# A change to a kernel

A Trainium2 kernel in Tile. Each change is traced through the code before it is run; then its result is given, and at the end why.

## The inputs

From the reference program:

~~~python
D_MODEL = 2048
BATCH = 1
SEQ = 256
DEPTH = 1
GRID_W = 64
HEAD_DIM = 128
N_HEADS = D_MODEL // HEAD_DIM
N_HEADS_NA = N_HEADS // 4
N_HEADS_DIL = N_HEADS - N_HEADS_NA
W_NA = N_HEADS_NA * HEAD_DIM
W_DIL = N_HEADS_DIL * HEAD_DIM
NA_ROWS = 8
NA_COLS = 16
NA_QCOLS = 16
NA_KCOLS = NA_QCOLS + NA_COLS
DIL_PAIRS = ((128, 1), (512, 4), (2048, 16))
D_FF = 5632
PLE_DIM = 256
ROPE_THETA = 10000.0
EPS = 1e-6
NEG = -1e30
kernel_name = "hymba_style_na_dilated_macaron_encoder"
_drawn_inputs = setup_inputs
def setup_inputs(seed: int = 0) -> dict:
    key = jax.random.key(seed)
    ks = jax.random.split(key, 24)
    D = D_MODEL
    f32 = jnp.float32
    def nrm(k, shape, scale):
        return jax.random.normal(k, shape, f32) * scale
    def gain(k):
        return 1.0 + 0.05 * jax.random.normal(k, (DEPTH, D), f32)
    return {
        "x": nrm(ks[0], (BATCH, SEQ, D), 1.0),
        "p": nrm(ks[1], (DEPTH, BATCH, SEQ, PLE_DIM), 1.0),
        "ffn1_pre_g": gain(ks[2]),
        "ffn1_w_gate": nrm(ks[3], (DEPTH, D, D_FF), D ** -0.5),
        "ffn1_w_up": nrm(ks[4], (DEPTH, D, D_FF), D ** -0.5),
        "ffn1_w_down": nrm(ks[5], (DEPTH, D_FF, D), D_FF ** -0.5),
        "ffn1_post_g": gain(ks[6]),
        "mix_pre_g": gain(ks[7]),
        "w_qkv": nrm(ks[8], (DEPTH, D, 3 * D), D ** -0.5),
        "na_rpb": nrm(ks[9], (DEPTH, N_HEADS_NA, 2 * NA_ROWS - 1, 2 * NA_COLS - 1), 0.1),
        "out_g": gain(ks[10]),
        "w_o": nrm(ks[11], (DEPTH, D, D), D ** -0.5),
        "mix_post_g": gain(ks[12]),
        "ffn2_pre_g": gain(ks[13]),
        "ffn2_w_gate": nrm(ks[14], (DEPTH, D, D_FF), D ** -0.5),
        "ffn2_w_up": nrm(ks[15], (DEPTH, D, D_FF), D ** -0.5),
        "ffn2_w_down": nrm(ks[16], (DEPTH, D_FF, D), D_FF ** -0.5),
        "ffn2_post_g": gain(ks[17]),
        "ple_pre_g": gain(ks[18]),
        "w_ple_gate": nrm(ks[19], (DEPTH, D, D), D ** -0.5),
        "w_ple_proj": nrm(ks[20], (DEPTH, PLE_DIM, D), PLE_DIM ** -0.5),
        "ple_post_g": gain(ks[21]),
    }
def setup_inputs(seed=0):
    import zlib
    import numpy as np
    out = dict(_drawn_inputs(seed))
    spreads = {}
    factors = {'ffn2_pre_g': 2.84, 'ffn2_post_g': 4.12, 'ple_pre_g': 18.896, 'ple_post_g': 3.03}
    for name, (base, spread) in spreads.items():
        noise = np.random.default_rng([zlib.crc32(name.encode()), seed]).standard_normal(out[name].shape)
        drawn = base * np.exp(spread * noise) if base else spread * noise
        out[name] = __import__('jax').numpy.asarray(drawn.astype(out[name].dtype))
    for name, factor in factors.items():
        out[name] = (out[name] * factor).astype(out[name].dtype)
    return out
~~~

## The kernel

This version passes the check below.

~~~python
from contextlib import ExitStack
import concourse.bass as bass
import concourse.tile as tile
from concourse import mybir
from concourse.masks import make_identity
from concourse._compat import with_exitstack
F32 = mybir.dt.float32
F32R = mybir.dt.float32r
AF = mybir.ActivationFunctionType
ALU = mybir.AluOpType
AX = mybir.AxisListType
PSUM = bass.MemoryType.PSUM
P = 128
D = 2048
S = 256
NT = S // P
DFF = 5632
PLE = 256
HD = 128
GW = 64
NB = 512
KB = NB // P
EPS = 1e-6
FF_GROUPS = (4, 4, 3)
SUPER = 8
MID = 3
BIG = 3.0e38
@with_exitstack
def encoder_layer(ctx: ExitStack, tc: tile.TileContext, a: dict, out: bass.AP):
    nc = tc.nc
    const = ctx.enter_context(tc.tile_pool(name="const", bufs=1))
    resid = ctx.enter_context(tc.tile_pool(name="resid", bufs=1))
    acts = ctx.enter_context(tc.tile_pool(name="acts", bufs=1))
    wpool = ctx.enter_context(tc.tile_pool(name="wpool", bufs=3))
    gpool = ctx.enter_context(tc.tile_pool(name="gpool", bufs=3))
    work = ctx.enter_context(tc.tile_pool(name="work", bufs=2))
    small = ctx.enter_context(tc.tile_pool(name="small", bufs=4))
    ps_acc = ctx.enter_context(tc.tile_pool(name="ps_acc", bufs=4, space=PSUM))
    ps_tr = ctx.enter_context(tc.tile_pool(name="ps_tr", bufs=2, space=PSUM))
    ps_o = ctx.enter_context(tc.tile_pool(name="ps_o", bufs=2, space=PSUM))
    ident = const.tile([P, P], F32, name="ident")
    make_identity(nc, ident)
    mhalf = const.tile([P, 8], F32, name="mhalf")
    nc.gpsimd.memset(mhalf, -0.5)
    def load_pairs(w, r0, nk, c0, g, piece=4):
        pairs = []
        for k0 in range(0, nk, piece):
            n = min(piece, nk - k0)
            raw = wpool.tile([P, 4, NB], F32, name="raw", bufs=3)
            rows_ = w[r0 + k0 * P : r0 + (k0 + n) * P, c0 : c0 + NB]
            raw_loads.append(nc.sync.dma_start(raw[:, :n], rows_.rearrange("(k p) n -> p k n", p=P)))
            for j in range(0, n, 2):
                wh = wpool.tile([P, 2, NB], F32R, name="wh", bufs=6)
                wl = wpool.tile([P, 2, NB], F32R, name="wl", bufs=6)
                if g is None:
                    nc.scalar.copy(wh, raw[:, j : j + 2])
                    nc.vector.tensor_tensor(wl, raw[:, j : j + 2], wh.bitcast(F32), op=ALU.subtract)
                else:
                    for i in range(2):
                        k = r0 // P + k0 + j + i
                        nc.scalar.activation(wh[:, i], raw[:, j + i], AF.Copy, scale=g[:, k : k + 1])
                        nc.vector.scalar_tensor_tensor(
                            wl[:, i], raw[:, j + i], g[:, k : k + 1], wh[:, i].bitcast(F32),
                            op0=ALU.mult, op1=ALU.subtract,
                        )
                pairs.append((wh, wl))
        return pairs
    later, raw_loads = [], []
    def product(acc, lhs, w, r0, c0, g=None, first=True, last=True, step=SUPER, ahead=None, mid=None, jobs=True):
        nk = len(lhs)
        s0 = 0
        while s0 < nk:
            n = (nk - s0) % step or step
            if ahead is not None:
                ahead()
            pairs = load_pairs(w, r0 + s0 * P, n, c0, g)
            for t in range(NT):
                tok = slice(t * P, (t + 1) * P)
                for k in range(n):
                    if mid is not None and t == NT - 1 and s0 + n == nk and k == n - MID:
                        mid()
                    wh, wl = pairs[k // 2]
                    xh, xl = lhs[s0 + k]
                    lead = first and s0 + k == 0
                    tail = last and s0 + k == nk - 1
                    nc.tensor.matmul(acc[t], xh[:, tok], wh[:, k % 2], start=lead, stop=False)
                    nc.tensor.matmul(acc[t], xl[:, tok], wh[:, k % 2], start=False, stop=False)
                    nc.tensor.matmul(acc[t], xh[:, tok], wl[:, k % 2], start=False, stop=tail)
            s0 += n
            if jobs:
                for job in later:
                    job()
                later.clear()
    def accs(name):
        return [ps_acc.tile([P, NB], F32, name=f"{name}{t}", tag="acc") for t in range(NT)]
    def gain(g, c0, name):
        t = gpool.tile([P, NB], F32, name=name, tag="gain")
        nc.sync.dma_start(t, bass.AP(tensor=g.tensor, offset=g.offset + c0, ap=[[0, P], [1, NB]]))
        return t
    def rsqrt_mean(v, n, scale):
        m = small.tile([P, 1], F32, name="m")
        r = small.tile([P, 1], F32, name="r", bufs=16)
        c = scale * scale
        nc.vector.tensor_reduce(m, v, axis=AX.X, op=ALU.add)
        nc.vector.tensor_scalar(m, m, c / n, c * EPS, op0=ALU.mult, op1=ALU.add)
        nc.gpsimd.tensor_tensor(r, m, mhalf[:, :1], op=ALU.pow)
        return r
    def squares(x, acc_col):
        sq = work.tile([P, NB], F32, name="sq", tag="sq")
        nc.scalar.activation(sq, x, AF.Square, accum_out=acc_col)
    def transposed_split(x, hi, lo, t):
        tr = ps_tr.tile([P, KB, P], F32, name="tr", tag="tr")
        for k in range(KB):
            nc.tensor.transpose(tr[:, k], x[:, k * P : (k + 1) * P], ident)
        tok = slice(t * P, (t + 1) * P)
        nc.scalar.copy(hi[:, :, tok], tr)
        nc.vector.tensor_tensor(lo[:, :, tok], tr, hi[:, :, tok].bitcast(F32), op=ALU.subtract)
    def new_split(pool, name, bufs):
        hi = pool.tile([P, KB, S], F32R, name=f"{name}_h", tag=f"{name}_h", bufs=bufs)
        lo = pool.tile([P, KB, S], F32R, name=f"{name}_l", tag=f"{name}_l", bufs=bufs)
        return hi, lo
    def rows(blocks):
        return [(hi[:, k], lo[:, k]) for hi, lo in blocks for k in range(KB)]
    h = resid.tile([P, NT, D], F32, name="h")
    row_g = const.tile([P, 5, D // P], F32, name="row_g")
    nc.sync.dma_start(row_g, a["row_gT"].rearrange("p (i k) -> p i k", i=5))
    xT = a["xT"].rearrange("(k p) s -> p k s", p=P)
    x_blocks = [new_split(acts, "u", D // NB) for _ in range(D // NB)]
    x_load = iter(range(0, D // P, 2))
    def load_x():
        k = next(x_load)
        hi, lo = (u[:, k % KB : k % KB + 2] for u in x_blocks[k // KB])
        xb = work.tile([P, 2, S], F32, name="xb", tag="hg")
        nc.sync.dma_start(xb, xT[:, k : k + 2])
        nc.scalar.copy(hi, xb)
        nc.vector.tensor_tensor(lo, xb, hi.bitcast(F32), op=ALU.subtract)
    h_load = iter(range(NT))
    def load_h():
        t = next(h_load)
        with tc.issue_after(raw_loads[-1].ins):
            nc.sync.dma_start(h[:, t], a["x"][t * P : (t + 1) * P])
    def prenorm_factor(t):
        ss = small.tile([P, D // NB], F32, name="ssh")
        for b in range(D // NB):
            squares(h[:, t, b * NB : (b + 1) * NB], ss[:, b : b + 1])
        return rsqrt_mean(ss, D, 1.0)
    def residual(fg, ssf, scale, blocks, rs):
        blocks += [new_split(acts, "u", D // NB) for _ in range(D // NB)]
        r = []
        for b0 in range(0, D // NB, 2):
            for t in range(NT):
                if b0 == 0:
                    r.append(rsqrt_mean(ssf[t], D, scale))
                for b in range(b0, b0 + 2):
                    cols = slice(b * NB, (b + 1) * NB)
                    nc.vector.scalar_tensor_tensor(
                        h[:, t, cols], fg[:, t, cols], r[t], h[:, t, cols], op0=ALU.mult, op1=ALU.add
                    )
                    transposed_split(h[:, t, cols], *blocks[b], t)
                yield
        later.append(lambda: rs.extend(prenorm_factor(t) for t in range(NT)))
    def square_sums():
        return [small.tile([P, D // NB], F32, name="ssf") for _ in range(NT)]
    def swiglu(pool, f, ssf, res, blocks, rs, g_pre, w_gate, w_up, w_down, g_post):
        lhs = rows(blocks)
        f0 = 0
        for gi, ng in enumerate(FF_GROUPS):
            hid = []
            for nb in range(f0, f0 + ng):
                gate, up = accs("gate"), accs("up")
                gs = []
                def gate_out():
                    for t in range(NT):
                        s = pool.tile([P, NB], F32, name="sig")
                        nc.scalar.activation(s, gate[t], AF.Sigmoid, scale=rs[t])
                        y = pool.tile([P, NB], F32, name="gs", bufs=3)
                        nc.vector.scalar_tensor_tensor(
                            y, gate[t], rs[t], s, op0=ALU.mult, op1=ALU.mult
                        )
                        gs.append(y)
                if rs is None:
                    product(gate, lhs, w_gate, 0, nb * NB, g=g_pre, step=2, ahead=load_x)
                    product(up, lhs, w_up, 0, nb * NB, g=g_pre, ahead=load_h)
                    rs = [prenorm_factor(t) for t in range(NT)]
                    gate_out()
                else:
                    product(gate, lhs, w_gate, 0, nb * NB, g=g_pre)
                    gate_out()
                    product(up, lhs, w_up, 0, nb * NB, g=g_pre)
                split = new_split(pool, "hid", 4)
                for t in range(NT):
                    y = pool.tile([P, NB], F32, name="hm")
                    nc.vector.scalar_tensor_tensor(y, up[t], rs[t], gs[t], op0=ALU.mult, op1=ALU.mult)
                    later.append(lambda y=y, split=split, t=t: transposed_split(y, *split, t))
                hid.append(split)
            last = gi == len(FF_GROUPS) - 1
            hrows = rows(hid)
            for b in range(D // NB):
                gp = gain(g_post, b * NB, "g_post") if last else None
                acc = accs("down")
                def down_out(t):
                    f_t = f[:, t, b * NB : (b + 1) * NB]
                    if gi == 0:
                        nc.scalar.copy(f_t, acc[t])
                    else:
                        nc.vector.tensor_tensor(f_t, f_t, acc[t], op=ALU.add)
                    if last:
                        squares(f_t, ssf[t][:, b : b + 1])
                        nc.vector.tensor_tensor(f_t, f_t, gp, op=ALU.mult)
                def mid():
                    down_out(0)
                    if last and b == D // NB - 1:
                        next(res)
                product(acc, hrows, w_down, f0 * NB, b * NB, mid=mid)
                down_out(1)
            f0 += ng
    with tc.tile_pool(name="ffn1", bufs=2) as pool:
        f = pool.tile([P, NT, D], F32, name="f", bufs=1)
        ssf, u_blocks, u_rs = square_sums(), [], []
        res = residual(f, ssf, 2.0, u_blocks, u_rs)
        swiglu(
            pool, f, ssf, res, x_blocks, None, row_g[:, 0],
            a["ffn1_w_gate"], a["ffn1_w_up"], a["ffn1_w_down"], a["ffn1_post_g"],
        )
        list(res)
    rs = u_rs
    mix = ctx.enter_context(ExitStack())
    pool = mix.enter_context(tc.tile_pool(name="mix", bufs=1))
    with ExitStack() as att:
        mconst = att.enter_context(tc.tile_pool(name="mconst", bufs=1))
        attn = att.enter_context(tc.tile_pool(name="attn", bufs=1))
        dil_bias = mconst.tile([P, NT, S], F32, name="dil_bias")
        nc.sync.dma_start(dil_bias, a["dil_bias"].rearrange("(t p) k -> p t k", p=P))
        na_mask = attn.tile([P, NT, S], F32, name="na_mask", tag="y", bufs=2)
        nc.sync.dma_start(na_mask, a["na_mask"].rearrange("(t p) k -> p t k", p=P))
        na_bias = mconst.tile([P, NT, 4, S], F32, name="na_bias")
        flip = mconst.tile([P, P], F32, name="flip")
        nc.sync.dma_start(flip, a["flip"])
        rpb = a["rpb_pad"]
        n_h, n_dr, n_dc = rpb.shape
        for t in range(NT):
            for h0 in range(0, n_h, 2):
                raw = attn.tile([P, 2, S], F32, name="na_raw", tag="pr", bufs=2)
                for j in range(2):
                    for i in range(2):
                        r = 2 * t + i
                        src = bass.AP(
                            tensor=rpb.tensor,
                            offset=rpb.offset + ((h0 + j) * n_dr + 7 - r) * n_dc,
                            ap=[[1, GW], [n_dc, S // GW], [1, GW]],
                        )
                        nc.sync.dma_start(
                            raw[i * GW : (i + 1) * GW, j].rearrange("p (a c) -> p a c", c=GW), src
                        )
                tr = ps_tr.tile([P, 2, S], F32, name="tr", tag="tr")
                nc.tensor.matmul(tr, flip, raw, start=True, stop=True)
                for j in range(2):
                    nc.vector.tensor_tensor(na_bias[:, t, h0 + j], tr[:, j], na_mask[:, t], op=ALU.add)
        rope = mconst.tile([P, NT, 2, HD], F32, name="rope")
        nc.sync.dma_start(rope, a["rope"].rearrange("(t p) c d -> p t c d", p=P))
        lhs = rows(u_blocks)
        rq = []
        def query_factor():
            for t in range(NT):
                r = small.tile([P, 1], F32, name="rq", bufs=2)
                nc.vector.tensor_scalar(r, rs[t], HD**-0.5, 0.0, op0=ALU.mult, op1=ALU.add)
                rq.append(r)
        later.append(query_factor)
        def heads_transposed(acc, fac, rotate, name):
            xT_ = attn.tile([P, KB, S], F32, name=name)
            def turn(y, t):
                tr = ps_tr.tile([P, KB, P], F32, name="tr", tag="tr")
                for k in range(KB):
                    nc.tensor.transpose(tr[:, k], y[:, k].rearrange("p a d -> p (a d)"), ident)
                nc.scalar.copy(xT_[:, :, t * P : (t + 1) * P], tr)
            for t in range(NT):
                y = attn.tile([P, KB, 2, HD // 2], F32, name="y", tag="y", bufs=2)
                src = acc[t].rearrange("p (h a d) -> p h a d", a=2, d=HD // 2)
                if rotate:
                    z = work.tile([P, KB, 2, HD // 2], F32, name="z", tag="sq")
                    cos = rope[:, t, 0].unsqueeze(1).broadcast_to([P, KB, HD])
                    nsin = rope[:, t, 1, : HD // 2].unsqueeze(1).broadcast_to([P, KB, HD // 2])
                    sin = rope[:, t, 1, HD // 2 :].unsqueeze(1).broadcast_to([P, KB, HD // 2])
                    nc.vector.scalar_tensor_tensor(
                        y.rearrange("p h a d -> p h (a d)"), acc[t].rearrange("p (h d) -> p h d", d=HD),
                        fac[t], cos, op0=ALU.mult, op1=ALU.mult,
                    )
                    nc.vector.scalar_tensor_tensor(
                        z[:, :, 0], src[:, :, 1], fac[t], nsin, op0=ALU.mult, op1=ALU.mult
                    )
                    nc.vector.scalar_tensor_tensor(
                        z[:, :, 1], src[:, :, 0], fac[t], sin, op0=ALU.mult, op1=ALU.mult
                    )
                    nc.vector.tensor_tensor(y, y, z, op=ALU.add)
                else:
                    nc.scalar.activation(y, src, AF.Copy, scale=fac[t])
                later.append(lambda y=y, t=t: turn(y, t))
            return xT_
        def attend(qT, kT, v, bias, o_split):
            for t in range(NT):
                tok = slice(t * P, (t + 1) * P)
                o = ps_o.tile([P, KB, HD], F32, name="o")
                den = small.tile([P, KB], F32, name="den")
                for h0 in range(0, KB, 2):
                    sc = ps_tr.tile([P, 2, S], F32, name="sc", tag="tr")
                    pr = attn.tile([P, 2, S], F32, name="pr", bufs=2)
                    for j in range(2):
                        hh = h0 + j
                        nc.tensor.matmul(sc[:, j], qT[:, hh, tok], kT[:, hh], start=True, stop=True)
                    for j in range(2):
                        hh = h0 + j
                        sb = attn.tile([P, S], F32, name="sb", bufs=2)
                        nmax = small.tile([P, 1], F32, name="nmax")
                        nc.vector.tensor_tensor_reduce(
                            sb, sc[:, j], bias(t, hh), -1.0, BIG,
                            op0=ALU.add, op1=ALU.min, accum_out=nmax,
                        )
                        nc.scalar.activation(
                            pr[:, j], sb, AF.Exp, bias=nmax, scale=-1.0, accum_out=den[:, hh : hh + 1]
                        )
                    pt = ps_tr.tile([P, 2, NT, P], F32, name="pt", tag="tr")
                    for j in range(2):
                        for kt in range(NT):
                            nc.tensor.transpose(pt[:, j, kt], pr[:, j, kt * P : (kt + 1) * P], ident)
                    pts = attn.tile([P, 2, NT, P], F32, name="pts", bufs=2)
                    nc.scalar.copy(pts, pt)
                    for j in range(2):
                        hh = h0 + j
                        for kt in range(NT):
                            nc.tensor.matmul(
                                o[:, hh], pts[:, j, kt], v[:, kt, hh * HD : (hh + 1) * HD],
                                start=kt == 0, stop=kt == NT - 1,
                            )
                sq = work.tile([P, KB, HD], F32, name="sq", tag="sq")
                nc.scalar.activation(sq, o, AF.Square)
                ss = small.tile([P, KB], F32, name="sso")
                nc.vector.tensor_reduce(ss, sq, axis=AX.X, op=ALU.add)
                d2 = small.tile([P, KB], F32, name="d2")
                nc.vector.scalar_tensor_tensor(d2, den, HD * EPS, den, op0=ALU.mult, op1=ALU.mult)
                nc.vector.tensor_tensor(ss, ss, d2, op=ALU.add)
                nc.vector.tensor_scalar(ss, ss, 1.0 / HD, 0.0, op0=ALU.mult, op1=ALU.add)
                ro = small.tile([P, KB], F32, name="ro")
                nc.gpsimd.tensor_tensor(ro, ss, mhalf[:, :KB], op=ALU.pow)
                on = work.tile([P, KB, HD], F32, name="on", tag="hg")
                nc.vector.tensor_tensor(
                    on, o, ro.unsqueeze(2).broadcast_to([P, KB, HD]), op=ALU.mult
                )
                on = on.rearrange("p h d -> p (h d)")
                later.append(lambda on=on, t=t: transposed_split(on, *o_split, t))
        w_na, w_dil = 4 * HD, 12 * HD
        o_blocks = []
        for g in range(4):
            if g == 0:
                c = (0, w_na, 2 * w_na)
            else:
                c = tuple(3 * w_na + i * w_dil + (g - 1) * NB for i in range(3))
            acc = accs("q")
            product(acc, lhs, a["w_qkv"], 0, c[0], g=row_g[:, 1])
            qT = heads_transposed(acc, rq, g > 0, "qT")
            acc = accs("k")
            product(acc, lhs, a["w_qkv"], 0, c[1], g=row_g[:, 1])
            kT = heads_transposed(acc, rs, g > 0, "kT")
            acc = accs("v")
            product(acc, lhs, a["w_qkv"], 0, c[2], g=row_g[:, 1])
            v = attn.tile([P, NT, NB], F32, name="v")
            for t in range(NT):
                nc.scalar.activation(v[:, t], acc[t], AF.Copy, scale=rs[t])
            o_split = new_split(pool, "hid", 4)
            if g == 0:
                bias = lambda t, hh: na_bias[:, t, hh]
            else:
                bias = lambda t, hh: dil_bias[:, t]
            attend(qT, kT, v, bias, o_split)
            o_blocks.append(o_split)
    lhs = rows(o_blocks)
    pool2 = mix.enter_context(tc.tile_pool(name="mix_f", bufs=1))
    f = pool2.tile([P, NT, D], F32, name="f")
    ssf, u_blocks, rs = square_sums(), [], []
    res = residual(f, ssf, 1.0, u_blocks, rs)
    early = 12
    def mix_out(b, acc, t, gp):
        squares(acc[t], ssf[t][:, b : b + 1])
        nc.vector.tensor_tensor(f[:, t, b * NB : (b + 1) * NB], acc[t], gp, op=ALU.mult)
    started = []
    for b in range(2):
        acc = accs("mo")
        product(acc, lhs[:early], a["w_o"], 0, b * NB, g=row_g[:, 4], last=False, jobs=b > 0)
        started.append(acc)
    for b in range(D // NB):
        gp = gain(a["mix_post_g"], b * NB, "g_post")
        acc = started[b] if b < 2 else accs("mo")
        def mid():
            mix_out(b, acc, 0, gp)
            if b == D // NB - 1:
                next(res)
        k0 = early if b < 2 else 0
        product(acc, lhs[k0:], a["w_o"], k0 * P, b * NB, g=row_g[:, 4], first=k0 == 0, mid=mid)
        mix_out(b, acc, 1, gp)
    list(res)
    mix.close()
    ffn2 = ctx.enter_context(ExitStack())
    f_pool = ffn2.enter_context(tc.tile_pool(name="f2", bufs=1, side="right"))
    p_pool = ctx.enter_context(tc.tile_pool(name="p", bufs=1))
    p_h = p_pool.tile([P, PLE // P, S], F32R, name="p_h")
    p_l = p_pool.tile([P, PLE // P, S], F32R, name="p_l")
    with tc.tile_pool(name="ffn2", bufs=2) as pool:
        pT = pool.tile([P, PLE // P, S], F32, name="pT", tag="hm")
        nc.sync.dma_start(pT, a["pT"].rearrange("(k p) s -> p k s", p=P))
        nc.scalar.copy(p_h, pT)
        nc.vector.tensor_tensor(p_l, pT, p_h.bitcast(F32), op=ALU.subtract)
        f = f_pool.tile([P, NT, D], F32, name="f")
        ssf, ple_blocks, ple_rs = square_sums(), [], []
        res = residual(f, ssf, 2.0, ple_blocks, ple_rs)
        swiglu(
            pool, f, ssf, res, u_blocks, rs, row_g[:, 2],
            a["ffn2_w_gate"], a["ffn2_w_up"], a["ffn2_w_down"], a["ffn2_post_g"],
        )
    pool = ctx.enter_context(tc.tile_pool(name="ple", bufs=1))
    p_rows = [(p_h[:, k], p_l[:, k]) for k in range(PLE // P)]
    pp = []
    for b in range(D // NB):
        acc = accs("pp")
        product(acc, p_rows, a["w_ple_proj"], 0, b * NB)
        for t in range(NT):
            y = pool.tile([P, NB], F32, name="pp", bufs=NT * D // NB)
            nc.scalar.copy(y, acc[t])
            pp.append(y)
    list(res)
    ffn2.close()
    rs = ple_rs
    lhs = rows(ple_blocks)
    z = pool.tile([P, NT, D], F32, name="z")
    ssz = square_sums()
    for b in range(D // NB):
        cols = slice(b * NB, (b + 1) * NB)
        gp = gain(a["ple_post_g"], b * NB, "g_post")
        acc = accs("pg")
        product(acc, lhs, a["w_ple_gate"], 0, b * NB, g=row_g[:, 3])
        for t in range(NT):
            s = pool.tile([P, NB], F32, name="sig", bufs=2)
            nc.scalar.activation(s, acc[t], AF.Sigmoid, scale=rs[t])
            nc.vector.tensor_tensor(s, s, pp[b * NT + t], op=ALU.mult)
            squares(s, ssz[t][:, b : b + 1])
            nc.vector.tensor_tensor(z[:, t, cols], s, gp, op=ALU.mult)
    for t in range(NT):
        r = rsqrt_mean(ssz[t], D, 1.0)
        for b in range(D // NB):
            cols = slice(b * NB, (b + 1) * NB)
            nc.vector.scalar_tensor_tensor(
                z[:, t, cols], z[:, t, cols], r, h[:, t, cols], op0=ALU.mult, op1=ALU.add
            )
            nc.sync.dma_start(out[t * P : (t + 1) * P, cols], z[:, t, cols])
def _shape_constants():
    import numpy as np
    inv = np.float32(10000.0) ** (-np.arange(0, HD, 2, dtype=np.float32) / np.float32(HD))
    ang = np.arange(S, dtype=np.float32)[:, None] * inv.astype(np.float32)[None, :]
    cos, sin = np.cos(ang).astype(np.float32), np.sin(ang).astype(np.float32)
    rope = np.stack([cos, cos, -sin, sin], axis=1).reshape(S, 2, HD)
    i, j = np.arange(S)[:, None], np.arange(S)[None, :]
    count = np.zeros((S, S), np.int64)
    for window, dil in ((128, 1), (512, 4), (2048, 16)):
        reach = window // (2 * dil)
        count += ((i - j) % dil == 0) & (np.abs(i // dil - j // dil) <= reach)
    dil_bias = np.where(count > 0, np.log(np.maximum(count, 1)), -1e30).astype(np.float32)
    qc, kc = np.arange(S)[:, None] % GW, np.arange(S)[None, :] % GW
    q0 = np.clip(qc - 8, 0, GW - 16)
    na_mask = np.where((kc >= q0) & (kc < q0 + 16), 0.0, -1e30).astype(np.float32)
    p = np.arange(P)
    flip = (p[None, :] == (p // GW * GW + GW - 1 - p % GW)[:, None]).astype(np.float32)
    return {"rope": rope, "dil_bias": dil_bias, "na_mask": na_mask, "flip": flip}
_WEIGHTS = [
    "ffn1_w_gate", "ffn1_w_up", "ffn1_w_down", "w_qkv", "w_o",
    "ffn2_w_gate", "ffn2_w_up", "ffn2_w_down", "w_ple_gate", "w_ple_proj",
]
_ROW_GAINS = ["ffn1_pre_g", "mix_pre_g", "ffn2_pre_g", "ple_pre_g", "out_g"]
_GAINS = ["ffn1_post_g", "mix_post_g", "ffn2_post_g", "ple_post_g"]
def kernel(**inputs):
    import numpy as np
    import concourse.bacc as bacc
    from concourse.bass_utils import run_bass_kernel_spmd
    x = np.asarray(inputs["x"])[0]
    arrays = {
        "x": x,
        "xT": x.T,
        "pT": np.asarray(inputs["p"])[0, 0].T,
        "row_gT": np.concatenate(
            [np.asarray(inputs[n])[0].reshape(D // P, P).T for n in _ROW_GAINS], axis=1
        ),
        "rpb_pad": np.pad(np.asarray(inputs["na_rpb"])[0], ((0, 0), (0, 0), (48, 48))),
    }
    for name in _WEIGHTS + _GAINS:
        arrays[name] = np.asarray(inputs[name])[0]
    arrays.update(_shape_constants())
    arrays = {k: np.ascontiguousarray(v) for k, v in arrays.items()}
    nc = bacc.Bacc("TRN2", target_bir_lowering=False, num_devices=1)
    aps = {
        k: nc.dram_tensor(f"in_{k}", v.shape, mybir.dt.from_np(v.dtype), kind="ExternalInput").ap()
        for k, v in arrays.items()
    }
    out = nc.dram_tensor("out", (S, D), F32, kind="ExternalOutput").ap()
    with tile.TileContext(nc) as tc:
        encoder_layer(tc, aps, out)
    r = run_bass_kernel_spmd(nc, [{f"in_{k}": v for k, v in arrays.items()}], core_ids=[0])
    return r.results[0]["out"].reshape(1, S, D)
~~~

## The check

Each version is built for the chip and then run in the instruction-level simulator with its race detector on. The run must end, and the outputs must be finite and agree with the reference within bounds. A version can fail by a data race, a semaphore race, a deadlock, NaN or inf, wrong values, a read of memory that it has not written, or a refusal by the build. The simulator fills memory that was never written with NaN and refuses most reads of bytes that still belong to an earlier tile. Tile gives a tile its slot at its first write; tiles of one tag take their slots in the order in which the code first writes them, while other ready work may be reordered; a deadlock over slots is found when the kernel is built. The race detector takes semaphore waits and drains, with what follows from them, as order. Queue order serves between TensorE's matmuls and transposes, except in the row-tile case below; on another engine it does not order a compute instruction's write after an earlier compute instruction's read, whatever the distance. It also counts as data races, when nothing orders them, two engines on one PSUM bank and 32-partition quadrant, reads included; two matmuls from different row tiles of one tiling mode into one bank and quadrant; and two Pool instructions in which different Q7 cores both read or both write the same 16 partitions, the cores being counted from each operand's start partition. A wait on an engine's compute instruction covers its earlier compute instructions. Most reads of SBUF or PSUM bytes last written under another tensor's name are refused, padding included.

## Change 1, to the kernel above

~~~diff
--- before.py
+++ after.py
@@ -50,13 +50,13 @@
             rows_ = w[r0 + k0 * P : r0 + (k0 + n) * P, c0 : c0 + NB]
             raw_loads.append(nc.sync.dma_start(raw[:, :n], rows_.rearrange("(k p) n -> p k n", p=P)))
             for j in range(0, n, 2):
-                wh = wpool.tile([P, 2, NB], F32R, name="wh", bufs=6)
-                wl = wpool.tile([P, 2, NB], F32R, name="wl", bufs=6)
+                wh = wpool.tile([P, 2, NB], F32R, name="wh", bufs=7)
+                wl = wpool.tile([P, 2, NB], F32R, name="wl", bufs=7)
                 if g is None:
                     nc.scalar.copy(wh, raw[:, j : j + 2])
                     nc.vector.tensor_tensor(wl, raw[:, j : j + 2], wh.bitcast(F32), op=ALU.subtract)
                 else:
-                    for i in range(2):
+                    for i in range(min(2, n - j)):
                         k = r0 // P + k0 + j + i
                         nc.scalar.activation(wh[:, i], raw[:, j + i], AF.Copy, scale=g[:, k : k + 1])
                         nc.vector.scalar_tensor_tensor(
@@ -66,13 +66,12 @@
                 pairs.append((wh, wl))
         return pairs
     later, raw_loads = [], []
-    def product(acc, lhs, w, r0, c0, g=None, first=True, last=True, step=SUPER, ahead=None, mid=None, jobs=True):
+    def product(acc, lhs, w, r0, c0, g=None, first=True, last=True, steps=None, ahead=None, mid=None, jobs=True):
         nk = len(lhs)
         s0 = 0
-        while s0 < nk:
-            n = (nk - s0) % step or step
+        for n in steps or [nk % SUPER] * (nk % SUPER > 0) + [SUPER] * (nk // SUPER):
             if ahead is not None:
-                ahead()
+                ahead(s0)
             pairs = load_pairs(w, r0 + s0 * P, n, c0, g)
             for t in range(NT):
                 tok = slice(t * P, (t + 1) * P)
@@ -126,17 +125,18 @@
     nc.sync.dma_start(row_g, a["row_gT"].rearrange("p (i k) -> p i k", i=5))
     xT = a["xT"].rearrange("(k p) s -> p k s", p=P)
     x_blocks = [new_split(acts, "u", D // NB) for _ in range(D // NB)]
-    x_load = iter(range(0, D // P, 2))
-    def load_x():
-        k = next(x_load)
+    def load_x(k):
+        if k % 2:
+            return
         hi, lo = (u[:, k % KB : k % KB + 2] for u in x_blocks[k // KB])
         xb = work.tile([P, 2, S], F32, name="xb", tag="hg")
         nc.sync.dma_start(xb, xT[:, k : k + 2])
         nc.scalar.copy(hi, xb)
         nc.vector.tensor_tensor(lo, xb, hi.bitcast(F32), op=ALU.subtract)
-    h_load = iter(range(NT))
-    def load_h():
-        t = next(h_load)
+    def load_h(k):
+        t = k // KB - NT
+        if t < 0:
+            return
         with tc.issue_after(raw_loads[-1].ins):
             nc.sync.dma_start(h[:, t], a["x"][t * P : (t + 1) * P])
     def prenorm_factor(t):
@@ -179,8 +179,8 @@
                         )
                         gs.append(y)
                 if rs is None:
-                    product(gate, lhs, w_gate, 0, nb * NB, g=g_pre, step=2, ahead=load_x)
-                    product(up, lhs, w_up, 0, nb * NB, g=g_pre, ahead=load_h)
+                    product(gate, lhs, w_gate, 0, nb * NB, g=g_pre, steps=[1, 1] + [2] * 7, ahead=load_x)
+                    product(up, lhs, w_up, 0, nb * NB, g=g_pre, steps=[4] * 4, ahead=load_h)
                     rs = [prenorm_factor(t) for t in range(NT)]
                     gate_out()
                 else:
@@ -233,7 +233,9 @@
         nc.sync.dma_start(dil_bias, a["dil_bias"].rearrange("(t p) k -> p t k", p=P))
         na_mask = attn.tile([P, NT, S], F32, name="na_mask", tag="y", bufs=2)
         nc.sync.dma_start(na_mask, a["na_mask"].rearrange("(t p) k -> p t k", p=P))
-        na_bias = mconst.tile([P, NT, 4, S], F32, name="na_bias")
+        na_bias = [
+            pool.tile([P, KB, S], F32, name="na_bias", tag=f"hid_{x}", bufs=4) for x in "hl"
+        ]
         flip = mconst.tile([P, P], F32, name="flip")
         nc.sync.dma_start(flip, a["flip"])
         rpb = a["rpb_pad"]
@@ -255,7 +257,7 @@
                 tr = ps_tr.tile([P, 2, S], F32, name="tr", tag="tr")
                 nc.tensor.matmul(tr, flip, raw, start=True, stop=True)
                 for j in range(2):
-                    nc.vector.tensor_tensor(na_bias[:, t, h0 + j], tr[:, j], na_mask[:, t], op=ALU.add)
+                    nc.vector.tensor_tensor(na_bias[t][:, h0 + j], tr[:, j], na_mask[:, t], op=ALU.add)
         rope = mconst.tile([P, NT, 2, HD], F32, name="rope")
         nc.sync.dma_start(rope, a["rope"].rearrange("(t p) c d -> p t c d", p=P))
         lhs = rows(u_blocks)
@@ -367,7 +369,7 @@
                 nc.scalar.activation(v[:, t], acc[t], AF.Copy, scale=rs[t])
             o_split = new_split(pool, "hid", 4)
             if g == 0:
-                bias = lambda t, hh: na_bias[:, t, hh]
+                bias = lambda t, hh: na_bias[t][:, hh]
             else:
                 bias = lambda t, hh: dil_bias[:, t]
             attend(qT, kT, v, bias, o_split)
@@ -400,9 +402,8 @@
     mix.close()
     ffn2 = ctx.enter_context(ExitStack())
     f_pool = ffn2.enter_context(tc.tile_pool(name="f2", bufs=1, side="right"))
-    p_pool = ctx.enter_context(tc.tile_pool(name="p", bufs=1))
-    p_h = p_pool.tile([P, PLE // P, S], F32R, name="p_h")
-    p_l = p_pool.tile([P, PLE // P, S], F32R, name="p_l")
+    p_h = work.tile([P, PLE // P, S], F32R, name="p_h", tag="hg")
+    p_l = work.tile([P, PLE // P, S], F32R, name="p_l", tag="hg")
     with tc.tile_pool(name="ffn2", bufs=2) as pool:
         pT = pool.tile([P, PLE // P, S], F32, name="pT", tag="hm")
         nc.sync.dma_start(pT, a["pT"].rearrange("(k p) s -> p k s", p=P))
~~~

### Trace

1. The hunks, in order.
- `load_pairs`: `wh` and `wl` go from 6 to 7 slots of 4096 B, and the gained path loops `range(min(2, n - j))`.
- `product`: `step` becomes a list `steps`, and `ahead` receives `s0`.
- `load_x(k)` and `load_h(k)`: the iterators are replaced by the index.
- First gate and up products: `steps=[1, 1] + [2] * 7` and `steps=[4] * 4`.
- `na_bias`: one 8 KiB tile in `mconst` becomes two 4 KiB tiles in the mix pool, tags `hid_h` and `hid_l`. The writer and the `bias` lambda follow.
- `p_h`, `p_l`: from their own pool to `work`, tag `hg` (2 slots).

2. Default step lists. `steps or [nk % SUPER] * (nk % SUPER > 0) + [SUPER] * (nk // SUPER)` parses as `steps or (A + B)`. The lengths used are 16, 12, 4 and 2, giving [8,8], [4,8], [4] and [2]. The old `(nk - s0) % step or step` gave the same: for 12, 4 and then 8. `mid` fires at `k == n - MID`, which is k=5 for a last step of 8 and k=1 for a last step of 4, so once per product. No remaining call passes `step=`.

3. The odd steps. 1+1+14 = 16.
- Trip 0: n=1, rows 0:128. The DMA rearrange gives [128,1,512] into `raw[:, :1]`. j=0 and `min(2, 1)` = 1, so only `wh[:, 0]` and `wl[:, 0]` are written, from `raw[:, 0]`, with gain column 0.
- Trip 1: s0=1, rows 128:256, `r0 // P` = 1, gain column 1, `lhs[1]`.
- Trip 2: s0=2, n=2, columns 2 and 3. Last trip: s0=14, columns 14 and 15.

Does anything read the unwritten half of the pair? The matmuls index `wh[:, k % 2]` with k in `range(1)`, so only half 0 is read. The `g is None` path still copies both halves, but its n is 2, 4 or 8. `lead` is true only at s0+k = 0 and the closing flag only at 15, so each accumulator keeps one group.

4. Who writes `lhs[1]` before trip 1? `load_x(0)` writes k 0 and 1 (`k % KB : k % KB + 2`), `load_x(1)` returns, and `load_x(2)` writes 2 and 3. The last call, `load_x(14)`, writes block 3, rows 2 and 3. That makes eight loads covering all 16 rows, each issued before the matmuls that read it.

5. `load_h` is called with 0, 4, 8, 12. `k // KB - NT` gives -2, -1, 0, 1, so `h[:, 0]` loads at 8 and `h[:, 1]` at 12. Both precede `rs = [prenorm_factor(t) ...]`. `raw_loads[-1]` exists and names an earlier DMA on the same engine, so the added edge points forward only.

6. Seven weight slots. A step of 8 allocates four pairs, at most 4 of 7 slots. A pair's last readers are the matmuls of its own step, which need only `lhs` and the accumulator banks. No step needs more slots than exist, and the first products hold four `acc` banks as before. Later jobs still run after a step's matmuls.

7. Does `na_bias` starve the hid slots? Tag `hid_h` in mix now sees `na_bias[0]`, o0, o1, o2, o3: five tiles over 4 slots, and likewise `hid_l`. First writes: `na_bias` during setup, o0 in jobs run in the g=1 q product, o1 in g=2, o2 in g=3, o3 in the jobs of the second `mo` product. The fifth tile needs the slot of `na_bias`, whose last readers are the `tensor_tensor_reduce` calls of g=0. These depend on nothing from o3, so no cycle forms. The first `mo` products read `lhs[:early]`, rows 0 to 11, which are o0 to o2. o3 is read only by `lhs[k0:]` after both token halves have been written.

8. Contents of `na_bias`. Each tile is [P, 4, 256]; h0 in 0, 2 and j in 0, 1 write all four heads for each t. `bias(t, hh)` reads `na_bias[t][:, hh]`, shape [P, 256], matching `sc[:, j]`. The dtype F32 is 4 bytes like F32R, so the slot size is unchanged at 4096 B. `pool` is the mix pool here, since `pool = mix.enter_context(...)` rebinds the name after the `ffn1` block has closed. Its bytes may have belonged to `ffn1`, whose readers all come earlier in code, `list(res)` included. Tile's releases order those reads before the new writes.

9. `p_h` and `p_l` in `hg`. Earlier users are `xb` (first gate product) and `on` (attention). The last two `on` tiles are read by the transposes of the second `mo` product's jobs, ahead of `mix.close()`. Is there a third `hg` user while both slots are held until the `pp` products? In ffn2, `rs` is a list, so `load_x` is not called; `squares` uses `sq`. None exists. Each is [P, 2, 256] × 4 B = 2048 B, the size of `xb` and `on`. `p_h` is written whole by ScalarE, `p_l` whole by VectorE, before `p_rows` is used.

10. Space, bytes per partition. const 512+32+320 = 864; resid 16384; acts 32768; wpool 24576+28672+28672 = 81920; gpool 6144; work 8192; small, 50 slots of 32, 1600. Base 147872.
- ffn1: 16384+4096+6144+32768+4096 = 63488, total 211360.
- Attention: mix 32768, mconst 2048+512+2048 = 4608, attn 4096+4096+4096+4096+2048+4096+4096 = 26624; total 211872.
- ffn2: f2 16384 plus 47104, total 211360.
- ple with f2: 147872+16384+36864 = 201120.

The Trainium skill's SBUF page gives about 208 KiB usable, 212992. The smallest margin is about 1,000 B. The passing kernel's attention total was 139680+32768+12800+26624 = 211872, the very same figure, so the new peak is no higher than one that already fitted. Keeping the `p` pool would have put ffn2 at 215456.

11. Operand legality. GpSimd gains no operand, so the PSUM rule is untouched. The `na_bias` add reads one PSUM tensor (`tr`) and one SBUF tensor, in keeping with the PSUM page's limit of one PSUM tensor input for VectorE. All compute operands start at partition 0. No bank changes owner.

12. Weighing. The riskiest new access is the fifth tile per hid tag, o3 over `na_bias`. It closes because `bias = lambda t, hh: na_bias[t][:, hh]` is chosen only at `g == 0`, three groups before o3's first write. Second is the half-written weight pair, closed by `wh[:, k % 2]` with k below n. Third is space, closed by the equal peak of 211872. No fault was found, and the version is expected to pass.

Verdict before the run: it passes the check (chance of passing: 93 in 100).

### Result

The version passed the check.

## Why change 1 passed

A near version read memory that it had not written, or went out of bounds:

~~~text
RuntimeError: Attempt to read data for sbuf tensor raw_117 (id: 22) accessed memory that's uninitialized
~~~

From that version to this one:

~~~diff
--- before.py
+++ after.py
@@ -57,5 +57,5 @@
                     nc.vector.tensor_tensor(wl, raw[:, j : j + 2], wh.bitcast(F32), op=ALU.subtract)
                 else:
-                    for i in range(2):
+                    for i in range(min(2, n - j)):
                         k = r0 // P + k0 + j + i
                         nc.scalar.activation(wh[:, i], raw[:, j + i], AF.Copy, scale=g[:, k : k + 1])
~~~

`steps=[1, 1] + [2] * 7` makes the first two weight loads one row block long. With `n` = 1 the DMA fills only `raw[:, :n]`, that is `raw[:, 0]`, of a tile with four such blocks. The loop `for j in range(0, n, 2)` still runs once, with `j` = 0.

The line that keeps this right is `for i in range(min(2, n - j))`: it runs once, so ScalarE and VectorE read only `raw[:, 0]`. The unwritten second halves of `wh` and `wl` do no harm, because the matmuls take `wh[:, k % 2]` and `wl[:, k % 2]` with `k` = 0 only.

The near version differs in this line alone. Its `range(2)` also reads `raw[:, 1]`, which the first one-block DMA never wrote. The message names `raw_117` as the tensor read while uninitialized. It gives neither column nor instruction, so the activation for `i` = 1 in the first one-block load is the likely reader.

The deciding rule, that most reads of bytes never written are refused, comes from the message and the stated check. Which bytes are written comes from the code.

On a chip. No chip run of this version is shown, and a pass in the simulator leaves that open.

The trace in hindsight. Step 3 decided the case: for `n` = 1 it derived that only `wh[:, 0]` and `wl[:, 0]` are written "from `raw[:, 0]`", and that the matmuls read "half 0". Its explicit question concerned the unwritten half of the weight pair. It did not spell out that the old loop would read unwritten `raw[:, 1]`, the tile named in the near version's message. Step 12 ranked the half-written pair second. The pass settles in the simulator the doubt over that pair. The list is 1 + 1 + 7 × 2 = 16 row blocks, as step 3 counted.

To carry over. When a step list gains an odd length in a loader that works in pairs, check that each conversion reads only the blocks its DMA filled, and that consumers index only the converted halves.
